# Hybrid token mixer: delta rule, spatial gate, Fourier branch, merged output

A Trainium2 kernel in Tile, and a series of changes to it. Each change is traced through the code, then its result is given.

The kernel projects 2176 tokens (2048 sample, 128 prompt) through `w_in`, runs three branches, and merges them with gates before an output projection and a normalisation. Matrices are held as fp16 high and low parts scaled by powers of two; `wlist` fixes the order in which `weight_step` reads, scales and splits the weights, and `getw` hands them out by position. `token_sums` writes sums and differences of the token quadrants to the DRAM tensors `sD`, and `last_merge` loads them back over `XQ` so that the last gate product needs fewer matmuls. TensorE accumulates in PSUM banks, ScalarE and VectorE evacuate and split, GpSimd adds and multiplies, and DMAs carry intermediates through DRAM. Tile's tracking of tile accesses and of pool slots orders all of it.

## The inputs

The reference program's inputs, by name, type and shape:

~~~text
x_prompt: float32 [1, 128, 1024]
x_sample: float32 [1, 2048, 1024]
state_delta: float32 [1, 1, 2, 4, 128, 128]
c: float32 [1, 1024]
c_ctx: float32 [1024]
ln_g: float32 [1, 1024]
w_ada: float32 [1, 1024, 3072]
b_ada: float32 [1, 3072]
w_in: float32 [1, 1024, 7696]
conv_w: float32 [1, 3, 1536]
a_log: float32 [1, 2, 4]
dt_bias: float32 [1, 2, 4]
o_norm_g: float32 [1, 128]
sgu_norm_g: float32 [1, 512]
w_spatial: float32 [1, 4, 128, 128]
b_spatial: float32 [1, 4, 128]
w_branch: float32 [1, 3, 512, 1024]
w_out: float32 [1, 1024, 1024]
final_g: float32 [1024]
~~~

## The kernel

This version passes the check below. Parts that the changes do not touch are left out, as marked.

~~~python
import math
from contextlib import ExitStack
import numpy as np
import concourse.bass as bass
import concourse.tile as tile
from concourse import mybir
from concourse._compat import with_exitstack
F32 = mybir.dt.float32
F16 = mybir.dt.float16
I32 = mybir.dt.int32
BF16 = mybir.dt.bfloat16
AF = mybir.ActivationFunctionType
ALU = mybir.AluOpType
PSUM = bass.MemoryType.PSUM
DRAM = bass.MemoryType.DRAM
AX = mybir.AxisListType
P = 128
D = 1024
KT = 8
NS = 2048
NP = 128
NTOK = NS + NP
NCH = NTOK // P
H = 4
WB = 512
EPS = 1e-6
C_QKV, C_BD, C_ZA, C_U, C_V, C_ZB, C_XC, C_ZC, C_G = 0, 1536, 1552, 2064, 2576, 3088, 3600, 4112, 4624
QUOTA = 1.6
SCAN = 1.3
MT = 0.015
XB = 4
AD = (0, 2, 4, 6)
CQ = 545
FS = 4096.0
OW = [(0, 1), (1, 3), (3, 6), (6, 8)]
TBS = [(0, 512), (512, 512), (1024, 512), (1536, 512), (2048, 128)]
_CONSTS = [
    ("ident", P), ("ones", P), ("tri_f", P), ("tri_b", P), ("neg_f", P), ("neg_b", P),
    ("m1f", 2), ("m1b", 2), ("m2f", 1), ("m2b", 1), ("bm", 4),
    ("dft2", P), ("dftcs", 2 * P), ("dftms", P), ("dfth", P),
    ("rc", P), ("rms", P), ("rmc", P), ("rxa", P), ("rxb", P),
]
_COFF = {}
_n = 0
# ... lines 45 to 47 left out
_CW = _n
_CF = _COFF["dft2"][0]
def _const_array():
# ... lines 51 to 69 left out
    f = np.zeros((64, 64))
    for n_, (kind, k) in enumerate(planes):
        ang = 2 * np.pi * (c * k % 64) / 64
        f[:, n_] = (np.cos(ang) if kind == "c" else np.sin(ang)) / 8.0
# ... lines 74 to 85 left out
    def bd(ms):
        m = np.zeros((P, P))
        for n_, x in enumerate(ms):
            m[n_ * 32:(n_ + 1) * 32, n_ * 32:(n_ + 1) * 32] = x
        return m
# ... lines 91 to 99 left out
def hybrid_flow_kernel(ctx: ExitStack, tc: tile.TileContext, x_prompt, x_sample, state_delta, c, c_ctx, ln_g, w_ada,
# ... lines 101 to 103 left out
    V, A, G, PE, SY = nc.vector, nc.scalar, nc.gpsimd, nc.tensor, nc.sync
    uid, rot = [0], [0]
    def nm(s):
        uid[0] += 1
        return f"{s}_{uid[0]}"
    def pool(stack, name, bufs, **kw):
        return stack.enter_context(tc.tile_pool(name=name, bufs=bufs, **kw))
    def sb(pl, shape, tag, dt=F32, bufs=None):
        kw = {} if bufs is None else {"bufs": bufs}
        return pl.tile(list(shape), dt, tag=tag, name=nm(tag), **kw)
# ... lines 114 to 122 left out
    def bank(pl, shape, tag="b"):
        if pl is ps_d:
            rot[0] += 1
            pl = ps_d[rot[0] % 3]
        return pl.tile(list(shape), F32, tag=tag, name=nm(tag))
    def dram(name, shape, dt=F32):
        return drp.tile(list(shape), dt, tag=name, name=name)
# ... lines 130 to 133 left out
    K = {n_: cst[:, a:b] for n_, (a, b) in _COFF.items() if b <= _CF}
# ... lines 135 to 139 left out
    def mm(out, l, r, start=True, stop=True):
        PE.matmul(out, l, r, start=start, stop=stop)
    def mm3(out, l, r):
        mm(out, l[0], r[0], True, False)
        mm(out, l[0], r[1], False, False)
        mm(out, l[1], r[0], False, True)
    def rsqrt(out, ss, mul, w):
        V.tensor_scalar(out, ss, mul, EPS, ALU.mult, ALU.add)
        G.tensor_tensor(out, out, mhalf.to_broadcast([P, w]), ALU.pow)
    def widened(ss, pl, tag):
        sb16 = sb(pl, [P, 1], tag + "b", BF16)
        V.tensor_copy(sb16, ss)
        return sb16
    def scales(ss, pl, tag, sb16=None):
        ps = bank(ps_x, [P, 1])
        mm(ps, ones16, widened(ss, pl, tag) if sb16 is None else sb16)
        t = sb(pl, [P, 4], tag)
        V.tensor_copy(t[:, 0:1], ps)
        h = t[:, 3:4].bitcast(I32)
        V.tensor_scalar(h, t[:, 0:1].bitcast(I32), 24, None, ALU.logical_shift_right)
        V.tensor_scalar(t[:, 1:2].bitcast(I32), h, -8388608.0, 204.0 * 8388608, ALU.mult, ALU.add)
        V.tensor_scalar(t[:, 2:3].bitcast(I32), h, 8388608.0, 50.0 * 8388608, ALU.mult, ALU.add)
        return t[:, 1:2], t[:, 2:3]
    def load_w(src, nkt, cols=P, hi=None, lo=None, tag="w", bufs=5):
        return convert(read_w(src, nkt, cols, tag), nkt, cols, hi, lo, tag, bufs)
    def read_w(src, nkt, cols=P, tag="w"):
        st = sb(wp, [P, nkt, cols], "wst" if cols == P else tag + "st", bufs=2 if cols == P else 1)
        SY.dma_start(st, src.rearrange("(k p) c -> p k c", p=P))
        return st
    def converting(w, st, nkt, cols=P, hi=None, lo=None, tag="w", bufs=5):
        wpool = bwp[0] if tag == "b" else wp
        if tag == "z":
            hi, lo = [sb(p0p, [P, nkt, cols], n_, F16, bufs=4) for n_ in ("zhi", "zlo")]
        if tag == "v":
            hi, lo = [t[:, vfilled[0]] for t in v4]
            vfilled[0] += 1
        w.hi = sb(wpool, [P, nkt, cols], tag + "hi", F16, bufs=bufs) if hi is None else hi
        w.lo = sb(wpool, [P, nkt, cols], tag + "lo", F16, bufs=bufs) if lo is None else lo
        ss = sb(wp, [P, 1], "wss", bufs=4)
        A.activation(w.lo, st, AF.Square, accum_out=ss)
        yield
        sb16 = widened(ss, wp, "wsc")
        if wnext[0] < 11:
            yield
        if wnext[0] < 16:
            s, inv = scales(None, wp, "wsc", sb16)
        else:
            with tc.high_priority():
                s, inv = scales(None, wp, "wsc", sb16)
        w.inv = sb(wp, [P, 1], "winv", bufs=10)
        V.tensor_mul(w.inv, inv, isx)
        yield
        A.activation(w.hi, st, AF.Copy, scale=s)
        V.scalar_tensor_tensor(w.lo, st, s, w.hi, ALU.mult, ALU.subtract)
    def convert(st, nkt, *args, **kw):
        w = _W()
        for _ in converting(w, st, nkt, *args, **kw):
            pass
        return w
    XQ = [[sb(xnp, [P, 2, 4, 1024], f"x{a}{b}", F16) for b in range(2)] for a in range(2)]
    xpr = sb(xnp, [P, 2, KT, NP], "xp", F16)
    def x_at(k, t0, tn):
        if t0 >= NS:
            return [xpr[:, l, k, t0 - NS:t0 - NS + tn] for l in range(2)]
        return [XQ[t0 // 1024][k // 4][:, l, k % 4, t0 % 1024:t0 % 1024 + tn] for l in range(2)]
    def x_all(t0, tn):
        return [x_at(k, t0, tn) for k in range(KT)]
    def gemm_T(ps, w, rhs, k0=0, start=True, stop=True):
        for i, (h, l) in enumerate(rhs):
            k = k0 + i
            mm(ps, w.hi[:, k, :], h, start and i == 0, False)
            mm(ps, w.hi[:, k, :], l, False, False)
            mm(ps, w.lo[:, k, :], h, False, stop and i == len(rhs) - 1)
            if k % 2:
                pace.part(h.shape[-1] / 400)
    def gemm_N(ps, lhs, w, c0, n):
        for k, (h, l) in enumerate(lhs):
            mm(ps, h, w.hi[:, k, c0:c0 + n], k == 0, False)
            mm(ps, h, w.lo[:, k, c0:c0 + n], False, False)
            mm(ps, l, w.hi[:, k, c0:c0 + n], False, k == KT - 1)
    w_in_, w_ada_, b_ada_ = w_in[0], w_ada[0], b_ada[0]
    xs_, xp_ = x_sample[0], x_prompt[0]
    def xrows(t0, n):
        return xs_[t0:t0 + n, :] if t0 < NS else xp_[t0 - NS:t0 - NS + n, :]
    wlist = []
    for c0 in [C_ZA + g * P for g in range(4)]:
        wlist.append((w_in_[:, c0:c0 + P], KT, "z", 4))
    for c0 in ([C_QKV + i * P for i in range(12)] + [C_V + g * P for g in range(4)]
               + [x_ + g * P for g in range(4) for x_ in (C_U, C_ZB)] + [x_ + g * P for g in range(4) for x_ in (C_XC, C_ZC)]):
        wlist.append((w_in_[:, c0:c0 + P], KT, "v" if C_V <= c0 < C_V + WB else "w", 4))
    gw_ = lambda n, db: w_in_[:, C_G + n * D + db * P:C_G + n * D + (db + 1) * P]
    bw_ = lambda n, db: (w_branch[0, n][:, db * P:(db + 1) * P], 4, "b", 2)
    for n in (1, 2):
        for db in range(KT):
            wlist += [(gw_(n, db), KT, "w", 4), bw_(n, db)]
    for j in range(4):
        wlist += [(gw_(0, j), KT, "w", 4), bw_(0, j)]
    wlist += [(gw_(0, 4 + j), 4, ("t2", j), 4) for j in range(4)]
    for j in range(4):
        wlist += [(gw_(0, 4 + j), KT, ("t1", j), 4), bw_(0, 4 + j)]
    for j in range(4):
        outs = [(w_out[0][:, i * P:(i + 1) * P], KT, "o", i) for i in range(KT)]
        wlist += [(gw_(0, 4 + j), KT, ("t3", j), 4)] + outs[OW[j][0]:OW[j][1]] + [bw_(0, 4 + j), bw_(0, j)]
    TS = [i for i, e in enumerate(wlist) if isinstance(e[2], tuple)]
    taux = {}
    def read_aux(i):
        if i in TS and i not in taux:
            kind, j = wlist[i][2]
            t_ = sb(upp[0], [P, KT, P], "wax", bufs=2)
            n_ = KT if kind == "t3" else 4
            SY.dma_start(t_[:, 0:n_], gw_(0, j)[0:n_ * P].rearrange("(k p) c -> p k c", p=P))
            taux[i] = t_
    upp, wout = [], []
    def summed(i, st):
        kind, ax = wlist[i][2][0], taux[i]
        a, b = st[:, 0:4], st[:, 4:8]
        if kind == "t1":
            G.tensor_tensor(a, a, ax[:, 0:4], ALU.subtract)
            return st
        if kind == "t2":
            G.tensor_tensor(b, b, a, ALU.subtract)
            G.tensor_tensor(b, b, ax[:, 0:4], ALU.add)
            return b
        G.tensor_tensor(ax[:, 4:8], ax[:, 4:8], ax[:, 0:4], ALU.subtract)
        G.tensor_tensor(a, b, a, ALU.subtract)
        G.tensor_tensor(b, ax[:, 4:8], a, ALU.subtract)
        return st
    v4, vfilled = [], [0]
    goal = [0]
    wdone, wnext, wread, wlate, bwp, wsteps = [], [0], [], [0], [], []
    def read_next():
        i = len(wread)
        if i < len(wlist):
            src, nkt, tag, bufs = wlist[i]
            sums_ = i in TS
            if sum((q in TS) == sums_ for q in range(len(wdone) - len(wsteps), i)) > 1:
                return
            if sums_:
                st = sb(upp[0], [P, KT, P], "wtx", bufs=2)
                SY.dma_start(st, src.rearrange("(k p) c -> p k c", p=P))
                wread.append(st)
            else:
                wread.append(read_w(src, nkt))
            if i > TS[0]:
                read_next()
    def begin():
        i = len(wdone)
        if i >= goal[0] or (wlist[i][2] == "b" and not bwp):
            return False
        if len(wread) == i:
            read_next()
        wdone.append(_W())
        if i in TS:
            wsteps.append(converting_sum(i))
        elif wlist[i][2] == "o":
            cs = slice(wlist[i][3] * P, (wlist[i][3] + 1) * P)
            wsteps.append(converting(wdone[i], wread[i], KT, hi=wout[0][:, :, cs], lo=wout[1][:, :, cs]))
        else:
            wsteps.append(converting(wdone[i], wread[i], wlist[i][1], tag=wlist[i][2], bufs=wlist[i][3]))
        return True
    def converting_sum(i):
        read_aux(i)
        st = summed(i, wread[i])
        yield
        nx = [q for q in TS if q > i]
        if nx:
            read_aux(nx[0])
        yield from converting(wdone[i], st, wlist[i][1], tag="w", bufs=4)
    def weight_step():
        if wlate[0] > 0:
            wlate[0] -= 1
            if wlate[0] == 0:
                read_next()
        if wsteps or begin():
            if next(wsteps[0], 1):
                wsteps.pop(0)
                wlate[0] = 2
    def fetch(upto):
        goal[0] = max(goal[0], min(upto, len(wlist)))
    def getw(n=1, ahead=0):
        i = wnext[0]
        wnext[0] += n
        fetch(i + n)
        while len(wdone) - len(wsteps) < i + n:
            weight_step()
        fetch(i + n + ahead)
        r = wdone[i:i + n]
        return r[0] if n == 1 else r
    def ahead(n):
        fetch(wnext[0] + n)
    class Pace:
        def __init__(self):
            self.gen, self.acc, self.quota, self.fine, self.given = None, 0.0, 1.0, False, 0.0
        def start(self, gen, quota):
            self.gen, self.acc, self.quota = gen, 0.0, quota
        def part(self, us):
            if self.fine:
                self.given += us
                self.steps(us)
        def tick(self, us):
            weight_step()
            self.steps(us - self.given)
            self.given = 0.0
        def steps(self, us):
            self.acc += us
            while self.gen is not None and self.acc >= self.quota:
                self.acc -= self.quota
                if next(self.gen, 0) == 0:
                    self.gen = None
        def drain(self):
            while self.gen is not None:
                if next(self.gen, 0) == 0:
                    self.gen = None
# ... lines 353 to 364 left out
    NPRM = 65
    prm = sb(p0p, [NPRM, P], "prm", bufs=1)
    pc = sb(cp, [P, NPRM], "pc")
    def columns():
        SY.dma_start(prm[0:8, :], ln_g.rearrange("o (k p) -> (o k) p", p=P))
        SY.dma_start(prm[8:44, :], conv_w[0].rearrange("t (k p) -> (t k) p", p=P))
        SY.dma_start(prm[44:48, :], sgu_norm_g.rearrange("o (k p) -> (o k) p", p=P))
        SY.dma_start(prm[48:49, :], o_norm_g)
        SY.dma_start(prm[49:65, :], b_ada[0, 0:2 * D].rearrange("(k p) -> k p", p=P))
        pp = bank(ps_x, [P, NPRM])
        PE.transpose(pp, prm, ident[:NPRM, :NPRM])
        V.tensor_copy(pc, pp)
# ... lines 377 to 383 left out
    def ada_sum(acc, st, ks, fresh=True):
        for g in range(2):
            for i, k in enumerate(ks):
                if i == 0 and fresh:
                    V.tensor_scalar(acc[:, g, :], st[:, i, :], scT[:, k, g:g + 1], None, ALU.mult)
                else:
                    V.scalar_tensor_tensor(acc[:, g, :], st[:, i, :], scT[:, k, g:g + 1], acc[:, g, :], ALU.mult, ALU.add)
    pa = bank(ps_x, [P, 16, 2])
    xts = {}
    def load_x(t0, tn):
        xt = sb(p0p, [P, tn // P, D], "xt")
        SY.dma_start(xt, xrows(t0, tn).rearrange("(j p) d -> p j d", p=P))
        xts[t0] = xt
# ... lines 397 to 475 left out
    def h3(ap):
        return ap.rearrange("p (h x) -> p h x", h=H)
    LP = NTOK + 4
# ... lines 479 to 495 left out
    def decays():
# ... lines 497 to 513 left out
        NH = 2 * NCH * H
# ... lines 515 to 544 left out
        HN = NH // 2
        for d, tri in ((0, "tri_f"), (1, "tri_b")):
            mm(pg[:, 0, d * HN:(d + 1) * HN], K[tri], flat(gg)[:, d * HN:(d + 1) * HN])
        mm(pg[:, 1, :], ones, flat(gg))
        gam = e0.rearrange("p (d c h) -> p d c h", d=2, h=H)
        V.tensor_copy(flat(gam), pg[:, 0, :])
        A.activation(flat(eg), flat(gam), AF.Exp)
        A.activation(flat(egl), pg[:, 1, :], AF.Exp)
        V.tensor_tensor(flat(ed), pg[:, 1, :], flat(gam), ALU.subtract)
        A.activation(flat(ed), flat(ed), AF.Exp)
        V.tensor_scalar(flat(ed), flat(ed), FS, None, ALU.mult)
        V.tensor_scalar(flat(neg), flat(eg), -1.0 / FS, None, ALU.mult)
        yield 1
        gamR = dram("gamR", [2, NCH * H, P])
        for d in range(2):
            pt = bank(ps_d, [HN, P])
            PE.transpose(pt, flat(gam)[:, d * HN:(d + 1) * HN], ident)
            gr = sb(a1p, [HN, P], "gr", bufs=1)
            V.tensor_copy(gr, pt)
            SY.dma_start(gamR[d], gr)
        negs = cst[:, _COFF["neg_f"][0]:_COFF["neg_b"][1]].rearrange("p (d o i) -> p d o i", d=2, o=1).to_broadcast([P, 2, H, P])
        def rows_of(t):
            if t % 5 in (0, 1):
                row = sb(dq, [P, 2, WB], "dc", bufs=2)
            elif t % 5 == 2:
                row = sb(dq, [P, 1024], "E").rearrange("p (d x) -> p d x", d=2)
            else:
                if t % 5 == 3:
                    xb[0] = sb(dq, [P, 2048], "XB")
                row = xb[0][:, (t % 5 - 3) * 1024:(t % 5 - 2) * 1024].rearrange("p (d x) -> p d x", d=2)
            row = row.rearrange("p d (h i) -> p d h i", h=H)
            for d in range(2):
                SY.dma_start(row[:, d], gamR[d, t * H:(t + 1) * H, :].rearrange("h (o i) -> o h i", o=1).to_broadcast([P, H, P]))
            return row
        def flush(t, row):
            A.activation(row, row, AF.Exp)
            dlast[0] = A.dma_start(decD[t], row.rearrange("p d h i -> p d (h i)"))
        xb = [None]
        ready = [rows_of(t) for t in range(3)]
        yield 1
        last = None
        for t in range(NCH):
            if t + 3 < NCH:
                ready.append(rows_of(t + 3))
            row = ready[t]
            g4 = gam[:, :, t, :].rearrange("p d (h o) -> p d h o", o=1).to_broadcast([P, 2, H, P])
            V.tensor_tensor(row, row, g4, ALU.subtract)
            V.tensor_tensor(row, row, negs, ALU.min)
            yield 1
            if last is not None:
                flush(*last)
            last = (t, row)
            yield 1
        flush(*last)
        yield 1
    sD = [dram(f"xs{i}", [P, 2, 4, 1024], F16) for i in range(4)]
    def token_sums():
        owed = []
        def pair_out(i, v, k, tb, lo):
            o = sb(ep, [P, WB], "st", bufs=3).bitcast(F16).rearrange("p (l t) -> p l t", l=2)
            A.copy(o[:, 0, :], v)
            lo.tensor_tensor(o[:, 1, :], v, o[:, 0, :], ALU.subtract)
            if owed:
                SY.dma_start(*owed.pop())
            owed.append((sD[i][:, :, k, tb:tb + 512], o))
        def whole(k, t0):
            t_ = sb(ep, [P, 512], "sg", bufs=4)
            h_, l_ = x_at(k, t0, 512)
            G.tensor_tensor(t_, h_, l_, ALU.add)
            return t_
        for tb in (0, 512):
            for k in range(4):
                x21, x22 = whole(k, tb), whole(4 + k, tb)
                V.tensor_tensor(x22, x21, x22, ALU.add)
                pair_out(0, x22, k, tb, V)
                yield 1
                x11 = whole(k, 1024 + tb)
                G.tensor_tensor(x21, x11, x21, ALU.subtract)
                pair_out(2, x21, k, tb, V)
                yield 1
                V.tensor_tensor(x11, x22, x11, ALU.subtract)
                pair_out(1, x11, k, tb, V)
                yield 1
                x12 = whole(4 + k, 1024 + tb)
                V.tensor_tensor(x12, x12, x11, ALU.subtract)
                pair_out(3, x12, k, tb, G)
                yield 1
        SY.dma_start(*owed.pop())
    sums = token_sums()
    flip, dlast = [0], [None]
    pace.start(decays(), 1.2)
    for ct in range(12):
        w = getw(1, 2 if ct < 6 else min(4, 15 - ct))
        for half in range(1):
            raw = sb(a1p, [P, LP], "raw")
            G.memset(raw[:, 0:1], 0.0)
            G.memset(raw[:, NS + 1:NS + 3], 0.0)
            G.memset(raw[:, LP - 1:LP], 0.0)
            for t0, tn in TBS:
                flip[0] ^= 1
                ps = bank(ps_d if flip[0] else ps_mm, [P, tn])
                gemm_T(ps, w, x_all(t0, tn))
                o = t0 + 1 if t0 < NS else t0 + 3
                with tc.high_priority():
                    A.activation(raw[:, o:o + tn], ps, AF.Copy, scale=w.inv)
                pace.tick(tn / 100)
            y = sb(a1p, [P, LP - 2], "cy")
            V.tensor_scalar(y, raw[:, 0:LP - 2], convw(0, ct), None, ALU.mult)
            V.scalar_tensor_tensor(y, raw[:, 1:LP - 1], convw(1, ct), y, ALU.mult, ALU.add)
            V.scalar_tensor_tensor(y, raw[:, 2:LP], convw(2, ct), y, ALU.mult, ALU.add)
            for c0 in range(0, LP - 2, CQ):
                c1 = min(c0 + CQ, LP - 2)
                A.activation(raw[:, 1 + c0:1 + c1], y[:, c0:c1], AF.Sigmoid)
                G.tensor_tensor(y[:, c0:c1], y[:, c0:c1], raw[:, 1 + c0:1 + c1], ALU.mult)
            G.dma_start(qkvD[ct], y)
            if ct < 4 or ct > 7:
                A.activation(raw[:, 1:LP - 1], y, AF.Square, accum_out=vqs[:, ct:ct + 1])
    wsn = sb(ep, [P, WB], "st", bufs=3).rearrange("p (g q) -> p g q", g=4)
    SY.dma_start(wsn, w_spatial[0].rearrange("g p q -> p g q"))
    pace.drain()
    with tc.issue_after(dlast[0].ins):
        for _ in sums:
            pass
    a1.close()
    kTD = [dram(f"kT{t}", [P, 2, WB], F16) for t in range(NCH)]
    qTD = [dram(f"qT{t}", [P, 2, WB], F16) for t in range(NCH)]
    kvD = [dram(f"kv{t}", [P, 2, WB]) for t in range(NCH)]
    nD = [[dram(f"n{d}_{t}", [P, 2, WB], F16) for t in range(NCH)] for d in range(2)]
    qkD = [[dram(f"qk{d}_{t}", [P, 2, WB], F16) for t in range(NCH)] for d in range(2)]
    ofD = [dram(f"of{t}", [P, WB]) for t in range(NCH)]
    obD = [dram(f"br{n}", [4, P, NTOK]) for n in range(3)]
    oss = [sb(cp, [P, 20], f"oss{n}") for n in range(3)]
    GROUPS = [[16], list(range(0, 4)), list(range(4, 8)), list(range(8, 12)), list(range(12, 16))]
    ndD = [dram(f"nd{g}", [2, len(ts), H, P, 32]) for g, ts in enumerate(GROUPS)]
    eD = [dram(f"ei{g}", [2, 32, len(ts), H * 512], F16) for g, ts in enumerate(GROUPS)]
    hs = lambda h: slice(h * P, (h + 1) * P)
    def chunk_off(t):
        return t * P if t < 16 else NS + 2
    def bc(col, n):
        return col.rearrange("p (h o) -> p h o", o=1).to_broadcast([P, H, n])
    d2 = pool(dl, "dqc", 1, side="right")
    def rows(part, t):
        x = sb(d2, [P, H, P], "kq" if part else "qr", bufs=3 if part else 2)
        SY.dma_start(x, qkvD[part * 4:part * 4 + 4, :, chunk_off(t):chunk_off(t) + P].rearrange("h p t -> p h t"))
        return x
    owed = []
    def late(dst, src):
        if owed:
            SY.dma_start(*owed.pop())
        if dst is not None:
            owed.append((dst, src))
    def prep(g, ci, t, nxt, held):
        tok = sb(dq, [P, 2, WB], "tok")
        ss = sb(dq, [P, 2, H], "ss2", bufs=2)
        cur = dict(held)
        def turned(part):
            ps = bank(ps_d, [P, WB])
            for h in range(H):
                PE.transpose(ps[:, hs(h)], cur[part][:, h, :], ident)
            return ps
        def norm(ps, i):
            sq = sb(dq, [P, WB], "sq")
            for h in range(H):
                A.activation(sq[:, hs(h)], ps[:, hs(h)], AF.Square, accum_out=ss[:, i, h:h + 1])
            V.tensor_scalar(ss[:, i, :], ss[:, i, :], EPS, None, ALU.add)
            G.tensor_tensor(ss[:, i, :], ss[:, i, :], mhalf.to_broadcast([P, H]), ALU.pow)
        def more(key, make):
            if nxt is not None:
                held[key] = make()
# ... lines 714 to 729 left out
        T = sb(d2, [P, 2, WB], "T", F16)
# ... lines 731 to 769 left out
    def decay_rows(t):
        dc = sb(dq, [P, 2, WB], "dc", bufs=2)
        SY.dma_start(dc, decD[t])
        return dc
    def base_inverse(g):
        nt = len(GROUPS[g])
        nb = 16 * nt
        XB = sb(dq, [P, 2048], "XB")
        X, tmp = XB[:, 0:1024], XB[:, 1024:2048]
        E = sb(dq, [P, 1024], "E")
# ... lines 780 to 808 left out
    def zeroed(cols, tag):
        t = sb(dq, [P, cols], tag, F16)
        G.memset(t, 0.0)
        return t
    def level(d, t):
# ... lines 814 to 833 left out
        ES = Ef.rearrange("p (h b l w c) -> p h b l w c", h=H, b=4, l=2, w=2)
# ... lines 835 to 869 left out
        yield R16
        def negated(hi, lo, src):
            A.activation(hi, src, AF.Copy, scale=-1.0 / FS)
            V.scalar_tensor_tensor(lo, src, -1.0 / FS, hi, ALU.mult, ALU.subtract)
# ... lines 874 to 880 left out
        Q = q_hi[0]
# ... lines 882 to 894 left out
    pair = lambda t_, h: (t_[:, 0, hs(h)], t_[:, 1, hs(h)])
    def split(t_, src, scale=1.0):
        A.activation(t_[:, 0, :], src, AF.Copy, scale=scale)
        V.scalar_tensor_tensor(t_[:, 1, :], src, scale, t_[:, 0, :], ALU.mult, ALU.subtract)
# ... lines 899 to 920 left out
    def scan():
# ... lines 922 to 937 left out
        R = next(lev)
# ... lines 939 to 948 left out
        for i_, (d, s_, t) in enumerate(order):
            if s_ == 0:
                S = S16 = None
# ... lines 952 to 1095 left out
    def silu_unit(ti, w):
        t0, tn = TBS[ti]
        ps = bank(ps_mm, [P, tn])
        gemm_T(ps, w, x_all(t0, tn))
        sg = sb(ep, [P, tn], "sg", bufs=4)
        with tc.high_priority():
            A.activation(sg, ps, AF.Sigmoid, scale=w.inv)
        with tc.high_priority():
            V.scalar_tensor_tensor(sg, ps, w.inv, sg, ALU.mult, ALU.mult)
        return sg
    def gate_unit(n, g, ti, w, src, sg=None):
        t0, tn = TBS[ti]
        own = sg is None
        if own:
            sg = silu_unit(ti, w)
        o = sb(ep, [P, tn], "st", bufs=3)
        G.tensor_tensor(o, sg, src, ALU.mult)
        A.activation(sg, o, AF.Square, accum_out=oss[n][:, g * 5 + ti:g * 5 + ti + 1])
        G.dma_start(obD[n][g, :, t0:t0 + tn], o)
        pace.tick(tn / 100 if own else 0.2)
# ... lines 1116 to 1129 left out
    def spatial(t, vn):
        vs = sb(bp, [P, 4, P], "vs", bufs=4)
        ps = bank(ps_x, [P, 4, P])
        for g in range(4):
            mm(ps[:, g, :], vn[:, g, :], wsT[:, g, :])
        for g in range(4):
            V.scalar_tensor_tensor(vs[:, g, :], ps[:, g, :], sgug(g), bsp[:, g, :], ALU.mult, ALU.add)
        vout.append((t, vs))
    def vstore():
        t, vs = vout.pop(0)
        SY.dma_start(vsD[:, :, t * P:(t + 1) * P].rearrange("g p t -> p g t"), vs)
# ... lines 1141 to 1201 left out
            def columns_of(q, xc):
                if q < 16:
                    ps = bank(ps_x, [P, 4, 64, 2])
                    for i in range(4):
                        mm(ps[:, i].rearrange("p a b -> p (a b)"), xc[:, i, :], K["dft2"])
                    V.tensor_copy(Y1[:, :, 2 * q:2 * q + 8].rearrange("p k (t r) -> p t k r", r=2), ps)
                    return None
                ps = bank(ps_x, [P, 2 * P])
                mm(ps, xc[:, 0, :], K["dftcs"])
                yp = sb(fp, [P, 4, P], "xc", bufs=2).rearrange("p a b -> p (a b)")[:, 0:2 * P]
                V.tensor_copy(yp, ps)
                return yp
# ... lines 1214 to 1229 left out
            def rows_in(q4):
                ps = bank(ps_x, [P, 4, P])
                for qq in range(4):
                    pl = q4 * 4 + qq
                    mm(ps[:, qq, :], Y1[:, pl * 4:pl * 4 + 4, :].rearrange("p a r -> p (a r)"), K["dfth"])
                X2 = X2s[q4 % 2]
                A.copy(X2[:, :, 0, 0:65], ps[:, :, 0:65])
                V.tensor_copy(X2[:, :, 0, 127:64:-1], ps[:, :, 1:64])
                A.copy(X2[:, :, 1, 1:64], ps[:, :, 65:P])
                V.tensor_scalar(X2[:, :, 1, 127:64:-1], ps[:, :, 65:P], -1.0, None, ALU.mult)
                return X2
# ... lines 1241 to 1277 left out
    HALVES = [(0, 1024, TBS[0:2]), (1024, 1152, TBS[2:])]
# ... lines 1279 to 1282 left out
    def o_all(t0, tn):
        return [(o16[:, 0, g, t0:t0 + tn], o16[:, 1, g, t0:t0 + tn]) for g in range(4)]
    def branch_scale(n, cols):
        ss = sb(ep, [P, 1], "bss2")
        V.tensor_reduce(ss, oss[n][:, 0:cols], AX.X, ALU.add)
        return scales(ss, ep, "bsc")
    def branch_block(n, s, t0, tn):
        for g in range(4):
            st = sb(ep, [P, tn], "st", bufs=3)
            SY.dma_start(st, obD[n][g, :, t0:t0 + tn])
            yield
            A.activation(o16[:, 0, g, t0:t0 + tn], st, AF.Copy, scale=s)
            V.scalar_tensor_tensor(o16[:, 1, g, t0:t0 + tn], st, s, o16[:, 0, g, t0:t0 + tn], ALU.mult, ALU.subtract)
    def merge(n, first, inv, each=None, halves=HALVES, mid=None, then=None):
        steps, sinv = iter(()), None
        for db in range(KT):
# ... lines 1299 to 1306 left out
            for h0, hn, tbs in halves:
# ... lines 1308 to 1339 left out
                if mid is not None and db == KT - 1:
                    mid(h0)
        for _ in steps:
            pass
        return sinv
    gateD = dram("gate", [2, D])
    def gate_rows():
        for blk in range(4):
            cs = slice(2 * D + blk * 256, 2 * D + (blk + 1) * 256)
            acc = sb(ep, [P, 512], "sg", bufs=4).rearrange("p (g c) -> p g c", g=2)
            for k0 in range(0, KT, 4):
                st = sb(wp, [P, 4, 256], "wst", bufs=2)
                SY.dma_start(st, w_ada_[k0 * P:(k0 + 4) * P, cs].rearrange("(k p) c -> p k c", p=P))
                yield 1
# ... lines 1354 to 1365 left out
    def finish_delta(db):
        if db == KT - 1:
            pace.drain()
    inv_ = merge(2, False, inv_, finish_delta, then=(0, 17))
    cs_.close()
    up = pool(ctx, "up", 1, side="right")
    upp.append(up)
    orp = pool(ctx, "orp", 1, side="right")
    whi, wlo = [XQ[1][i].rearrange("p l k t -> p (l k t)").rearrange("p (k c) -> p k c", k=KT) for i in range(2)]
    winv = sb(orp, [P, KT], "winv8")
    wout.extend([whi, wlo])
    def out_prep(t, mt, pair_):
        SY.dma_start(mt, mD[:, :, t * P:(t + 1) * P].rearrange("k p t -> p k t"))
        mh, ml = [pair_.bitcast(F16)[:, i * 1024:(i + 1) * 1024] for i in range(2)]
        flat = mt.rearrange("p k t -> p (k t)")
        ss = sb(orp, [P, 1], "mss", bufs=2)
        with tc.high_priority():
            A.activation(ml, flat, AF.Square, accum_out=ss)
            s, inv = scales(ss, orp, "msc")
            A.activation(mh, flat, AF.Copy, scale=s)
            V.scalar_tensor_tensor(ml, flat, s, mh, ALU.mult, ALU.subtract)
        pre.append([x_.rearrange("p (k t) -> p k t", k=KT) for x_ in (mh, ml)] + [inv])
    def out_inv_w(j):
        for i in range(*OW[j]):
            V.tensor_mul(winv[:, i:i + 1], getw(1, 3).inv, sx)
    def out_inv(e):
        inv8 = sb(orp, [P, KT], "inv8", bufs=6)
        V.tensor_scalar(inv8, winv, e[2], None, ALU.mult)
        e[2] = inv8
    pre, gp, slots = [], [], []
    def half_gate(i):
        t = sb(ep, [P, 512], "st", bufs=3)
        SY.dma_start(t, gateD[1:2, i * 512:(i + 1) * 512].to_broadcast([P, 512]))
        gp.append(t)
    def scale_gate(out, src, inv):
        k = inv.shape[-1]
        G.tensor_tensor(out.rearrange("p (k x) -> p k x", k=k), src.rearrange("p (k x) -> p k x", k=k),
                        inv.rearrange("p (k o) -> p k o", o=1).to_broadcast([P, k, P]), ALU.mult)
    order = [16] + list(range(8, 16)) + list(range(8))
    def last_merge(n, inv):
        (A21, A22), (A11, A12) = XQ
        T1_, T2_ = [(1024, 512), (1536, 512), (NS, NP)], [(0, 512), (512, 512)]
        U = [sb(up, [P, 1152], f"u2{j}") for j in range(4)]
        M5 = [sb(up, [P, 1024], f"m5{j}") for j in range(4)]
        nkc = lambda t_, o, tn: [(t_[:, 0, k, o:o + tn], t_[:, 1, k, o:o + tn]) for k in range(4)]
        pr = lambda k0: [(xpr[:, 0, k0 + k, :], xpr[:, 1, k0 + k, :]) for k in range(4)]
        at1 = lambda t_, t0, tn: nkc(t_, t0 - 1024, tn)
        rows = {}
        def work(k=1):
            for _ in range(k):
                weight_step()
        def row(db, h0, hn):
            t_ = sb(big, [P, hn], "mrow", bufs=2)
            SY.dma_start(t_, mD[db][:, h0:h0 + hn])
            return t_
        def scaled(bw):
            binv = sb(ep, [P, 2], "binv4", bufs=4)
            V.tensor_mul(binv[:, 0:1], inv, bw.inv)
            V.tensor_mul(binv[:, 1:2], binv[:, 0:1], sx)
            return binv[:, 1:2]
        def product(bw, bi, sg, mr, t0, tn):
            ps = bank(ps_d, [P, tn])
            gemm_T(ps, bw, o_all(t0, tn))
            with tc.high_priority():
                V.scalar_tensor_tensor(sg, ps, bi, sg, ALU.mult, ALU.mult)
            G.tensor_tensor(mr, mr, sg, ALU.add)
            work()
        def plus(dst, ps, sc_, other):
            with tc.high_priority():
                V.scalar_tensor_tensor(dst, ps, sc_, other, ALU.mult, ALU.add)
        def shut(src, ps, w):
            sg = sb(ep, list(ps.shape), "sg", bufs=4)
            plus(sg, ps, w.inv, src)
            with tc.high_priority():
                A.activation(sg, sg, AF.Sigmoid)
            return sg
        SY.dma_start(A21, sD[1])
        for j in range(4):
            w, bw = getw(2, 2)
            bi, mr = scaled(bw), row(j, 1024, 1152)
            for t0, tn in T1_:
                ps = bank(ps_mm, [P, tn])
# ... lines 1448 to 1460 left out
        for j in range(4):
# ... lines 1462 to 1464 left out
            for t0, tn in T1_:
# ... lines 1466 to 1469 left out
                work(2)
            next(gates, 0)
            if j == 0:
                SY.dma_start(A11, sD[0])
                SY.dma_start(A12, sD[3])
        for _ in gates:
            pass
        for k in range(0, 4, 2):
            t_ = [sb(ep, [P, 2, NP], "sg", bufs=4) for _ in range(2)]
            for q in range(2):
                G.tensor_tensor(t_[q], xpr[:, 0, 4 * q + k:4 * q + k + 2], xpr[:, 1, 4 * q + k:4 * q + k + 2], ALU.add)
            G.tensor_tensor(t_[0], t_[0], t_[1], ALU.add)
            A.copy(xpr[:, 0, 4 + k:6 + k], t_[0])
            G.tensor_tensor(xpr[:, 1, 4 + k:6 + k], t_[0], xpr[:, 0, 4 + k:6 + k], ALU.subtract)
        for j in range(4):
            w, bw = getw(2, 2)
            bi, mr = scaled(bw), row(4 + j, 1024, 1152)
            for t0, tn in T1_[:2]:
                ps = bank(ps_mm, [P, tn])
                gemm_T(ps, w, at1(A11, t0, tn))
                o_ = slice(t0 - 1024, t0 - 1024 + tn)
                plus(M5[j][:, o_], ps, w.inv, U[j][:, o_])
                work(2)
            if j == 0:
                SY.dma_start(A21, sD[2])
            next(gates, 0)
            for t0, tn in T1_:
                ps = bank(ps_mm, [P, tn])
                gemm_T(ps, w, at1(A12, t0, tn) if t0 < NS else pr(4), 4)
                sg = shut((M5 if t0 < NS else U)[j][:, t0 - 1024:t0 - 1024 + tn], ps, w)
                work()
                product(bw, bi, sg, mr[:, t0 - 1024:t0 - 1024 + tn], t0, tn)
            next(gates, 0)
            G.dma_start(mD[4 + j][:, 1024:NTOK], mr)
        for j in range(4):
            w = getw(1, 5)
            m2 = row(4 + j, 0, 1024)
            s2, s1 = [], []
            for t0, tn in T2_:
                ps = bank(ps_mm, [P, tn])
                gemm_T(ps, w, nkc(A21, t0, tn))
                s2.append(shut(M5[j][:, t0:t0 + tn], ps, w))
                u_ = U[j][:, t0:t0 + tn]
                plus(u_, ps, w.inv, u_)
                work(3)
            out_inv_w(j)
            b2, b1 = getw(2, 5)
            i2, i1 = scaled(b2), scaled(b1)
            for i, (t0, tn) in enumerate(T2_):
                ps = bank(ps_mm, [P, tn])
                gemm_T(ps, w, nkc(A22, t0, tn), 4)
                s1.append(shut(U[j][:, t0:t0 + tn], ps, w))
                work(3)
                product(b2, i2, s2[i], m2[:, t0:t0 + tn], t0, tn)
                work(2)
                if j == 3 and i == 0:
                    slots.extend(M5[:3] + [sb(up, [P, KT, P], "wtx", bufs=2).rearrange("p k t -> p (k t)") for _ in range(2)])
                    for q, t in enumerate(order[:5]):
                        mt = U[q][:, 0:1024].rearrange("p (k t) -> p k t", k=KT) if q < 3 else sb(up, [P, KT, P], "wax", bufs=2)
                        out_prep(t, mt, slots[q])
            G.dma_start(mD[4 + j][:, 0:1024], m2)
            next(gates, 0)
            m1 = row(j, 0, 1024)
            for i, (t0, tn) in enumerate(T2_):
                if j == 3 and i == 1:
                    for e in pre:
                        out_inv(e)
                    for q in range(2):
                        half_gate(q)
                        scale_gate(gp[q], gp[q], pre[0][2][:, 4 * q:4 * q + 4])
                product(b1, i1, s1[i], m1[:, t0:t0 + tn], t0, tn)
                work(3)
            G.dma_start(mD[j][:, 0:1024], m1)
            next(gates, 0)
    last_merge(0, inv_)
    ms_.close()
    wo = _W()
    wo.hi, wo.lo = whi, wlo
    op = pool(ctx, "op", 2)
    gb = sb(op, [P, D], "gb", bufs=1)
# ... lines 1550 to 1553 left out
    for i_, t in enumerate(order):
        mh, ml, inv8 = pre[i_]
        xr = sb(op, [P, D], "xr")
        SY.dma_start(xr, xrows(t * P, P))
        hh = sb(op, [P, D], "hh")
        if i_:
            gt = sb(op, [P, D], "gt")
            scale_gate(gt, gb, inv8)
        for i in range(2):
            cs = slice(i * 512, (i + 1) * 512)
            ps = bank(ps_mm, [P, 512])
            gemm_N(ps, [(mh[:, k, :], ml[:, k, :]) for k in range(KT)], wo, i * 512, 512)
            dst, gc = (hh[:, cs], gt[:, cs]) if i_ else (gp[i], gp[i])
            with tc.high_priority():
                V.tensor_tensor(dst, ps, gc, ALU.mult)
            (V if i_ == 16 else G).tensor_tensor(hh[:, cs], dst, xr[:, cs], ALU.add)
            if i_ == 16:
                A.activation(xr[:, cs], hh[:, cs], AF.Square, accum_out=part[:, i:i + 1])
        if i_ < 12:
            out_prep(order[i_ + 5], sb(op, [P, KT, P], "mt"), slots[i_ % 5])
            out_inv(pre[-1])
        ss2 = sb(op, [P, 1], "hss")
        if i_ == 16:
            G.tensor_tensor(ss2, part[:, 0:1], part[:, 1:2], ALU.add)
        else:
            A.activation(xr, hh, AF.Square, accum_out=ss2)
        rsqrt(ss2, ss2, 1.0 / D, 1)
        for cs in ([slice(0, 512), slice(512, D)] if i_ == 16 else [slice(0, D)]):
            V.scalar_tensor_tensor(hh[:, cs], hh[:, cs], ss2, fg[:, cs], ALU.mult, ALU.mult)
            SY.dma_start(y_sample[0, t * P:(t + 1) * P, cs] if t < 16 else y_prompt[0, :, cs], hh[:, cs])
_INS = ['x_prompt', 'x_sample', 'state_delta', 'c', 'c_ctx', 'ln_g', 'w_ada', 'b_ada', 'w_in', 'conv_w', 'a_log',
        'dt_bias', 'o_norm_g', 'sgu_norm_g', 'w_spatial', 'b_spatial', 'w_branch', 'w_out', 'final_g']
_OUTS = [((1, NP, D), 'float32'), ((1, NS, D), 'float32'), ((1, 1, 2, H, P, P), 'float32')]
def kernel(**inputs):
# ... lines 1588 to 1594 left out
    for name in _INS + ["consts"]:
        a = _const_array() if name == "consts" else _np.ascontiguousarray(inputs[name])
        arrays[f"in_{name}_dram"] = a
        args.append(nc.dram_tensor(f"in_{name}_dram", a.shape, _mybir.dt.from_np(a.dtype), kind="ExternalInput").ap())
    for i, (shape, dtype) in enumerate(_OUTS):
        dt = _mybir.dt.from_np(_np.dtype(dtype))
        args.append(nc.dram_tensor(f"out_{i}_dram", shape, dt, kind="ExternalOutput").ap())
    with _tile.TileContext(nc, schedule_with_timeline_sim=True) as tc:
        hybrid_flow_kernel(tc, *args)
    r = _run(nc, [arrays], core_ids=[0])
    return tuple(r.results[0][f"out_{i}_dram"] for i in range(len(_OUTS)))
~~~

## The check

Each version is built for the chip and then run in the instruction-level simulator with its race detector on. The run must end, and the outputs must be finite and agree with the reference within bounds. A version can fail by a data race (a PSUM bank conflict among them), a semaphore race, a deadlock, NaN or inf, wrong values, a read of memory that it has not written, or a refusal by the build. The simulator fills memory that was never written with NaN and refuses most reads of bytes that still belong to an earlier tile. Tile gives a tile its slot at its first write; tiles of one tag take their slots in the order in which the code first writes them, while other ready work may be reordered; a deadlock over slots is found when the kernel is built.

## Change 1, to the kernel above

~~~diff
--- before.py
+++ after.py
@@ -32,7 +32,6 @@
 AD = (0, 2, 4, 6)
 CQ = 545
 FS = 4096.0
-OW = [(0, 1), (1, 3), (3, 6), (6, 8)]
 TBS = [(0, 512), (512, 512), (1024, 512), (1536, 512), (2048, 128)]
 _CONSTS = [
     ("ident", P), ("ones", P), ("tri_f", P), ("tri_b", P), ("neg_f", P), ("neg_b", P),
@@ -181,11 +180,7 @@
         sb16 = widened(ss, wp, "wsc")
         if wnext[0] < 11:
             yield
-        if wnext[0] < 16:
-            s, inv = scales(None, wp, "wsc", sb16)
-        else:
-            with tc.high_priority():
-                s, inv = scales(None, wp, "wsc", sb16)
+        s, inv = scales(None, wp, "wsc", sb16)
         w.inv = sb(wp, [P, 1], "winv", bufs=10)
         V.tensor_mul(w.inv, inv, isx)
         yield
@@ -238,8 +233,8 @@
     for j in range(4):
         wlist += [(gw_(0, 4 + j), KT, ("t1", j), 4), bw_(0, 4 + j)]
     for j in range(4):
-        outs = [(w_out[0][:, i * P:(i + 1) * P], KT, "o", i) for i in range(KT)]
-        wlist += [(gw_(0, 4 + j), KT, ("t3", j), 4)] + outs[OW[j][0]:OW[j][1]] + [bw_(0, 4 + j), bw_(0, j)]
+        wlist += [(gw_(0, 4 + j), KT, ("t3", j), 4), bw_(0, 4 + j), bw_(0, j)]
+        wlist += [(w_out[0][:, i * P:(i + 1) * P], KT, "o", i) for i in (2 * j, 2 * j + 1)]
     TS = [i for i, e in enumerate(wlist) if isinstance(e[2], tuple)]
     taux = {}
     def read_aux(i):
@@ -578,7 +573,7 @@
             return row
         def flush(t, row):
             A.activation(row, row, AF.Exp)
-            dlast[0] = A.dma_start(decD[t], row.rearrange("p d h i -> p d (h i)"))
+            A.dma_start(decD[t], row.rearrange("p d h i -> p d (h i)"))
         xb = [None]
         ready = [rows_of(t) for t in range(3)]
         yield 1
@@ -631,7 +626,7 @@
                 yield 1
         SY.dma_start(*owed.pop())
     sums = token_sums()
-    flip, dlast = [0], [None]
+    flip = [0]
     pace.start(decays(), 1.2)
     for ct in range(12):
         w = getw(1, 2 if ct < 6 else min(4, 15 - ct))
@@ -648,6 +643,8 @@
                 with tc.high_priority():
                     A.activation(raw[:, o:o + tn], ps, AF.Copy, scale=w.inv)
                 pace.tick(tn / 100)
+                if ct > 1 and tn == 512:
+                    next(sums, None)
             y = sb(a1p, [P, LP - 2], "cy")
             V.tensor_scalar(y, raw[:, 0:LP - 2], convw(0, ct), None, ALU.mult)
             V.scalar_tensor_tensor(y, raw[:, 1:LP - 1], convw(1, ct), y, ALU.mult, ALU.add)
@@ -662,9 +659,6 @@
     wsn = sb(ep, [P, WB], "st", bufs=3).rearrange("p (g q) -> p g q", g=4)
     SY.dma_start(wsn, w_spatial[0].rearrange("g p q -> p g q"))
     pace.drain()
-    with tc.issue_after(dlast[0].ins):
-        for _ in sums:
-            pass
     a1.close()
     kTD = [dram(f"kT{t}", [P, 2, WB], F16) for t in range(NCH)]
     qTD = [dram(f"qT{t}", [P, 2, WB], F16) for t in range(NCH)]
@@ -1385,9 +1379,6 @@
             A.activation(mh, flat, AF.Copy, scale=s)
             V.scalar_tensor_tensor(ml, flat, s, mh, ALU.mult, ALU.subtract)
         pre.append([x_.rearrange("p (k t) -> p k t", k=KT) for x_ in (mh, ml)] + [inv])
-    def out_inv_w(j):
-        for i in range(*OW[j]):
-            V.tensor_mul(winv[:, i:i + 1], getw(1, 3).inv, sx)
     def out_inv(e):
         inv8 = sb(orp, [P, KT], "inv8", bufs=6)
         V.tensor_scalar(inv8, winv, e[2], None, ALU.mult)
@@ -1502,7 +1493,8 @@
             next(gates, 0)
             G.dma_start(mD[4 + j][:, 1024:NTOK], mr)
         for j in range(4):
-            w = getw(1, 5)
+            w, b2, b1 = getw(3, 5)
+            i2, i1 = scaled(b2), scaled(b1)
             m2 = row(4 + j, 0, 1024)
             s2, s1 = [], []
             for t0, tn in T2_:
@@ -1512,9 +1504,6 @@
                 u_ = U[j][:, t0:t0 + tn]
                 plus(u_, ps, w.inv, u_)
                 work(3)
-            out_inv_w(j)
-            b2, b1 = getw(2, 5)
-            i2, i1 = scaled(b2), scaled(b1)
             for i, (t0, tn) in enumerate(T2_):
                 ps = bank(ps_mm, [P, tn])
                 gemm_T(ps, w, nkc(A22, t0, tn), 4)
@@ -1529,6 +1518,8 @@
                         out_prep(t, mt, slots[q])
             G.dma_start(mD[4 + j][:, 0:1024], m2)
             next(gates, 0)
+            for i in (2 * j, 2 * j + 1):
+                V.tensor_mul(winv[:, i:i + 1], getw().inv, sx)
             m1 = row(j, 0, 1024)
             for i, (t0, tn) in enumerate(T2_):
                 if j == 3 and i == 1:
~~~

The change advances `token_sums` inside the projection loop instead of after `pace.drain()`, places the "o" weights after each pair of branch weights in `wlist`, and drops a high-priority block. Two things are to be checked: whether the calls of `next(sums, None)` exhaust the generator, final `owed` store included, and whether every `getw` in `last_merge` takes entries in `wlist` order.

`token_sums` passes through 2 values of `tb`, 4 of `k` and 4 yields each, so it stops 32 times and ends on the 33rd advance. `TBS` has four blocks of 512 tokens and `ct > 1` leaves ten values of `ct`, which gives 40 calls. Each `pair_out` after the first emits the store appended before it. The 32nd store waits in `owed` until the 33rd call, at the first block of `ct` 10, reaches `SY.dma_start(*owed.pop())`; the other seven calls return the default. All 32 pieces of `sD` are stored ahead of `last_merge` in code order, and Tile makes the loads wait for them.

Each final step of `wlist` lists five entries: "t3", `bw_(0, 4 + j)`, `bw_(0, j)` and "o" entries `2 * j` and `2 * j + 1`. `getw(3, 5)` takes the first three as `w, b2, b1`. The two later `getw()` calls take the "o" entries, and their `inv` fills the `winv` columns of the same numbers. Five taken against five listed keeps all four steps aligned.

Verdict: it passes the check.

Result: the version passed the check.

## Change 2, on top of change 1

~~~diff
--- before.py
+++ after.py
@@ -240,7 +240,7 @@
     def read_aux(i):
         if i in TS and i not in taux:
             kind, j = wlist[i][2]
-            t_ = sb(upp[0], [P, KT, P], "wax", bufs=2)
+            t_ = sb(upp[0], [P, KT, P], "wax", bufs=1)
             n_ = KT if kind == "t3" else 4
             SY.dma_start(t_[:, 0:n_], gw_(0, j)[0:n_ * P].rearrange("(k p) c -> p k c", p=P))
             taux[i] = t_
@@ -263,20 +263,9 @@
     goal = [0]
     wdone, wnext, wread, wlate, bwp, wsteps = [], [0], [], [0], [], []
     def read_next():
-        i = len(wread)
-        if i < len(wlist):
-            src, nkt, tag, bufs = wlist[i]
-            sums_ = i in TS
-            if sum((q in TS) == sums_ for q in range(len(wdone) - len(wsteps), i)) > 1:
-                return
-            if sums_:
-                st = sb(upp[0], [P, KT, P], "wtx", bufs=2)
-                SY.dma_start(st, src.rearrange("(k p) c -> p k c", p=P))
-                wread.append(st)
-            else:
-                wread.append(read_w(src, nkt))
-            if i > TS[0]:
-                read_next()
+        if len(wread) < min(len(wdone) - len(wsteps) + 2, len(wlist)):
+            src, nkt, tag, bufs = wlist[len(wread)]
+            wread.append(read_w(src, KT if isinstance(tag, tuple) else nkt))
     def begin():
         i = len(wdone)
         if i >= goal[0] or (wlist[i][2] == "b" and not bwp):
@@ -1368,26 +1357,36 @@
     whi, wlo = [XQ[1][i].rearrange("p l k t -> p (l k t)").rearrange("p (k c) -> p k c", k=KT) for i in range(2)]
     winv = sb(orp, [P, KT], "winv8")
     wout.extend([whi, wlo])
-    def out_prep(t, mt, pair_):
+    def out_prep(t, pl, tag, hl=None):
+        mt = sb(pl, [P, KT, P], tag, bufs=2)
         SY.dma_start(mt, mD[:, :, t * P:(t + 1) * P].rearrange("k p t -> p k t"))
-        mh, ml = [pair_.bitcast(F16)[:, i * 1024:(i + 1) * 1024] for i in range(2)]
-        flat = mt.rearrange("p k t -> p (k t)")
+        if hl is None:
+            mh = sb(orp, [P, KT, P], "mh", F16, bufs=3)
+            ml = sb(orp, [P, KT, P], "ml", F16, bufs=3)
+        else:
+            mh = sb(wp, [P, KT, P], "whi", F16, bufs=4)
+            ml = sb(wp, [P, KT, P], "wlo", F16, bufs=4)
         ss = sb(orp, [P, 1], "mss", bufs=2)
         with tc.high_priority():
-            A.activation(ml, flat, AF.Square, accum_out=ss)
+            A.activation(ml, mt, AF.Square, accum_out=ss)
             s, inv = scales(ss, orp, "msc")
-            A.activation(mh, flat, AF.Copy, scale=s)
-            V.scalar_tensor_tensor(ml, flat, s, mh, ALU.mult, ALU.subtract)
-        pre.append([x_.rearrange("p (k t) -> p k t", k=KT) for x_ in (mh, ml)] + [inv])
-    def out_inv(e):
+            A.activation(mh, mt, AF.Copy, scale=s)
+            V.scalar_tensor_tensor(ml, mt, s, mh, ALU.mult, ALU.subtract)
         inv8 = sb(orp, [P, KT], "inv8", bufs=6)
-        V.tensor_scalar(inv8, winv, e[2], None, ALU.mult)
-        e[2] = inv8
-    pre, gp, slots = [], [], []
+        V.tensor_scalar(inv8, winv, inv, None, ALU.mult)
+        return mh, ml, inv8
+    pre, gp = [], []
     def half_gate(i):
         t = sb(ep, [P, 512], "st", bufs=3)
         SY.dma_start(t, gateD[1:2, i * 512:(i + 1) * 512].to_broadcast([P, 512]))
         gp.append(t)
+    def ahead_out(h0):
+        if h0:
+            for i, t in enumerate(order[:5]):
+                pre.append(out_prep(t, *((wp, "wst") if i % 3 else (big, "mrow")), None if i < 3 else wp))
+            for i in range(2):
+                half_gate(i)
+                scale_gate(gp[i], gp[i], pre[0][2][:, 4 * i:4 * i + 4])
     def scale_gate(out, src, inv):
         k = inv.shape[-1]
         G.tensor_tensor(out.rearrange("p (k x) -> p k x", k=k), src.rearrange("p (k x) -> p k x", k=k),
@@ -1511,11 +1510,6 @@
                 work(3)
                 product(b2, i2, s2[i], m2[:, t0:t0 + tn], t0, tn)
                 work(2)
-                if j == 3 and i == 0:
-                    slots.extend(M5[:3] + [sb(up, [P, KT, P], "wtx", bufs=2).rearrange("p k t -> p (k t)") for _ in range(2)])
-                    for q, t in enumerate(order[:5]):
-                        mt = U[q][:, 0:1024].rearrange("p (k t) -> p k t", k=KT) if q < 3 else sb(up, [P, KT, P], "wax", bufs=2)
-                        out_prep(t, mt, slots[q])
             G.dma_start(mD[4 + j][:, 0:1024], m2)
             next(gates, 0)
             for i in (2 * j, 2 * j + 1):
@@ -1523,11 +1517,7 @@
             m1 = row(j, 0, 1024)
             for i, (t0, tn) in enumerate(T2_):
                 if j == 3 and i == 1:
-                    for e in pre:
-                        out_inv(e)
-                    for q in range(2):
-                        half_gate(q)
-                        scale_gate(gp[q], gp[q], pre[0][2][:, 4 * q:4 * q + 4])
+                    ahead_out(1)
                 product(b1, i1, s1[i], m1[:, t0:t0 + tn], t0, tn)
                 work(3)
             G.dma_start(mD[j][:, 0:1024], m1)
@@ -1561,8 +1551,7 @@
             if i_ == 16:
                 A.activation(xr[:, cs], hh[:, cs], AF.Square, accum_out=part[:, i:i + 1])
         if i_ < 12:
-            out_prep(order[i_ + 5], sb(op, [P, KT, P], "mt"), slots[i_ % 5])
-            out_inv(pre[-1])
+            pre.append(out_prep(order[i_ + 5], op, "mt"))
         ss2 = sb(op, [P, 1], "hss")
         if i_ == 16:
             G.tensor_tensor(ss2, part[:, 0:1], part[:, 1:2], ALU.add)
~~~

The change reads every weight through "wst" two entries ahead, gives "wax" one slot, and lets `out_prep` allocate its own staging and `mh`/`ml` tiles. Two things are to be checked: whether the three "mh" and "ml" slots can be recycled without a circular wait in the output loop, and whether each "wax" tile's last read precedes, in code order, the next one's load.

`ahead_out(1)` puts entries 0 to 2 of `pre` in the three "mh" and "ml" slots and entries 3 and 4 in "whi" and "wlo". Turn `i_` of the output loop prepares entry `i_ + 5` after its own `gemm_N` calls. Entries 5, 6 and 7 therefore take slots whose readers are already emitted. Entry 8, emitted in turn 3, needs the slot of entry 5, which is read in turn 5; from there on entry n waits for the `gemm_N` of entry n − 3.

That `gemm_N` needs its own pair, `wo` and a `ps_mm` bank, and nothing of entry n. Every wait points to a smaller entry number, and ready work of turns 4 and 5 may pass the held write, so no circle closes.

`converting_sum` emits `summed(i, wread[i])`, with every use of `taux[i]`, before its `yield`, and `read_aux(nx[0])` after it. `weight_step` advances only `wsteps[0]`, so two summations never interleave. Each load into the single "wax" slot follows the last use of the earlier tile and waits for its release.

Verdict: it passes the check.

Result: the version passed the check.

## Change 3, to the kernel above

~~~diff
--- before.py
+++ after.py
@@ -238,8 +238,8 @@
     for j in range(4):
         wlist += [(gw_(0, 4 + j), KT, ("t1", j), 4), bw_(0, 4 + j)]
     for j in range(4):
-        outs = [(w_out[0][:, i * P:(i + 1) * P], KT, "o", i) for i in range(KT)]
-        wlist += [(gw_(0, 4 + j), KT, ("t3", j), 4)] + outs[OW[j][0]:OW[j][1]] + [bw_(0, 4 + j), bw_(0, j)]
+        wlist += [(gw_(0, 4 + j), KT, ("t3", j), 4), bw_(0, 4 + j), bw_(0, j)]
+        wlist += [(w_out[0][:, i * P:(i + 1) * P], KT, "o", i) for i in (2 * j, 2 * j + 1)]
     TS = [i for i, e in enumerate(wlist) if isinstance(e[2], tuple)]
     taux = {}
     def read_aux(i):
~~~

The change moves the "o" entries of `wlist` behind the two branch weights of each final-merge step, two per step, and leaves the consuming code as it was. Two things are to be checked: whether `out_inv_w` and `getw(2, 5)` receive the kinds of weight they expect, and whether no conversion into `whi` or `wlo` overwrites `XQ[1]` data that a later `gemm_T` reads.

Each final step now lists "t3", `bw_(0, 4 + j)`, `bw_(0, j)`, then two "o" entries, and `getw` hands them out by position. At `j` 0, `w = getw(1, 5)` takes "t3". `OW[0]` is `(0, 1)`, so `out_inv_w` takes one entry, `bw_(0, 4)`, and its `inv` enters column 0 of `winv`. `getw(2, 5)` returns `bw_(0, 0)` as `b2` and "o" 0 as `b1`. At `j` 1, `w` is "o" 1. The steps take 4, 5, 6 and 5 entries, 20 in all, so no index runs out and the shapes still fit.

The last "t1" step's `getw(2, 2)` raises the goal only as far as `bw_(0, 4)`. Conversions into `whi` and `wlo` start in the final loop, after the last `gemm_T` on `A11` and `A12`, so the second place holds.

The first place decides. Tokens 0 to 1023 are merged with wrong matrices. All eight columns of `winv` come from "t3" or branch weights, and `inv8` carries those scales into every output chunk, the prompt's included.

Verdict: it gives wrong values.

Result: the version gave wrong values.

~~~text
output 0 (1, 128, 1024): relative error 3.939e-01 (under 2e-2 is asked for); farthest at (0, 84, 483): -11.911703109741211 for -6.578253269195557
output 1 (1, 2048, 1024): relative error 5.651e-01 (under 2e-2 is asked for); farthest at (0, 971, 280): 5.835251808166504 for -4.680545806884766
output 2 (1, 1, 2, 4, 128, 128): relative error 2.657e-06 (under 2e-2 is asked for); farthest at (0, 0, 1, 1, 83, 122): 1.4140928983688354 for 1.4141007661819458
~~~

## Change 4, on top of change 2

~~~diff
--- before.py
+++ after.py
@@ -632,8 +632,6 @@
                 with tc.high_priority():
                     A.activation(raw[:, o:o + tn], ps, AF.Copy, scale=w.inv)
                 pace.tick(tn / 100)
-                if ct > 1 and tn == 512:
-                    next(sums, None)
             y = sb(a1p, [P, LP - 2], "cy")
             V.tensor_scalar(y, raw[:, 0:LP - 2], convw(0, ct), None, ALU.mult)
             V.scalar_tensor_tensor(y, raw[:, 1:LP - 1], convw(1, ct), y, ALU.mult, ALU.add)
~~~

The change removes the two lines that advance the `sums` generator inside the projection loop over `ct`. Two things are to be checked: whether all four `sD` tensors are written before `last_merge` loads them into `A21`, `A11` and `A12`, and whether the "st" and "sg" slots of `ep` are still first written and released in an order that later users can follow.

`sums = token_sums()` creates a generator, and none of its body runs until something advances it. In the version it starts from, the deleted `next(sums, None)` did that; the loop `for _ in sums:` that the kernel above has behind `pace.drain()` is already gone there. The body holds the calls of `pair_out`, whose `owed` entries are the stores into `sD[i]`. Without an advance, none of the 32 pieces is stored.

`last_merge` opens its loads with `SY.dma_start(A21, sD[1])`. The loads of `sD[0]` and `sD[3]` come in its second loop and that of `sD[2]` in the "t1" loop, so `sD[1]` is met first. The transfer reads the whole `[P, 2, 4, 1024]` tensor, all of it memory that was never written, which the simulator fills with NaN. A chip would feed whatever the DRAM held into `gemm_T`.

The slots of `ep` give no trouble: the generator requests no "sg" or "st" tile, and `wsn` takes one of three "st" slots.

Verdict: it produces NaN or inf.

Result: the version produced NaN or inf.

~~~text
NonfiniteError: xs1_1437 has 1048576 nan elements, 100%
~~~

## Change 5, on top of change 1

~~~diff
--- before.py
+++ after.py
@@ -32,6 +32,7 @@
 AD = (0, 2, 4, 6)
 CQ = 545
 FS = 4096.0
+OW = [(0, 1), (1, 3), (3, 6), (6, 8)]
 TBS = [(0, 512), (512, 512), (1024, 512), (1536, 512), (2048, 128)]
 _CONSTS = [
     ("ident", P), ("ones", P), ("tri_f", P), ("tri_b", P), ("neg_f", P), ("neg_b", P),
@@ -643,7 +644,7 @@
                 with tc.high_priority():
                     A.activation(raw[:, o:o + tn], ps, AF.Copy, scale=w.inv)
                 pace.tick(tn / 100)
-                if ct > 1 and tn == 512:
+                if ct < 4 or ct > 8:
                     next(sums, None)
             y = sb(a1p, [P, LP - 2], "cy")
             V.tensor_scalar(y, raw[:, 0:LP - 2], convw(0, ct), None, ALU.mult)
~~~

The change advances `sums` after every token block of `ct` 0 to 3 and 9 to 11, rather than after 512-token blocks from `ct` 2, and restores the constant `OW`. Two things are to be checked: whether those calls carry `token_sums` past its last yield to the final `owed` store, and whether "sg" and "st" tiles held across the pause block no other first write.

The condition admits `ct` 0 to 3 and 9 to 11, seven values, and the call follows each of the five blocks of `TBS`, which gives 35 calls. `token_sums` has 2 × 4 × 4 = 32 yields and ends on the 33rd advance. Twenty advances fall in `ct` 0 to 3, five each in `ct` 9 and 10, and the 33rd is the third block of `ct` 11. It emits the last `owed` store; the remaining two calls return the default.

The long pause follows advance 20, the fourth yield of `tb` 512 and `k` 0. All accesses to that pass's `x21`, `x22`, `x11` and `x12` are then emitted, so the four "sg" slots free themselves without a later call. One of three "st" slots is still held, by the `o` whose store sits in `owed`. That store needs only `o`, already written, so a first write waiting for the slot waits for nothing that depends on it. `wsn` is first written after the loop, behind the final store. `OW` emits no instruction.

Verdict: it passes the check.

Result: the version passed the check.

## Change 6, on top of change 2

~~~diff
--- before.py
+++ after.py
@@ -240,7 +240,7 @@
     def read_aux(i):
         if i in TS and i not in taux:
             kind, j = wlist[i][2]
-            t_ = sb(upp[0], [P, KT, P], "wax", bufs=1)
+            t_ = sb(upp[0], [P, KT, P], "wax", bufs=2)
             n_ = KT if kind == "t3" else 4
             SY.dma_start(t_[:, 0:n_], gw_(0, j)[0:n_ * P].rearrange("(k p) c -> p k c", p=P))
             taux[i] = t_
@@ -263,9 +263,20 @@
     goal = [0]
     wdone, wnext, wread, wlate, bwp, wsteps = [], [0], [], [0], [], []
     def read_next():
-        if len(wread) < min(len(wdone) - len(wsteps) + 2, len(wlist)):
-            src, nkt, tag, bufs = wlist[len(wread)]
-            wread.append(read_w(src, KT if isinstance(tag, tuple) else nkt))
+        i = len(wread)
+        if i < len(wlist):
+            src, nkt, tag, bufs = wlist[i]
+            sums_ = i in TS
+            if sum((q in TS) == sums_ for q in range(len(wdone) - len(wsteps), i)) > 1:
+                return
+            if sums_:
+                st = sb(upp[0], [P, KT, P], "wtx", bufs=2)
+                SY.dma_start(st, src.rearrange("(k p) c -> p k c", p=P))
+                wread.append(st)
+            else:
+                wread.append(read_w(src, nkt))
+            if i > TS[0]:
+                read_next()
     def begin():
         i = len(wdone)
         if i >= goal[0] or (wlist[i][2] == "b" and not bwp):
@@ -1361,8 +1372,8 @@
         mt = sb(pl, [P, KT, P], tag, bufs=2)
         SY.dma_start(mt, mD[:, :, t * P:(t + 1) * P].rearrange("k p t -> p k t"))
         if hl is None:
-            mh = sb(orp, [P, KT, P], "mh", F16, bufs=3)
-            ml = sb(orp, [P, KT, P], "ml", F16, bufs=3)
+            mh, ml = mhl[nmh[0] % 3]
+            nmh[0] += 1
         else:
             mh = sb(wp, [P, KT, P], "whi", F16, bufs=4)
             ml = sb(wp, [P, KT, P], "wlo", F16, bufs=4)
@@ -1375,7 +1386,7 @@
         inv8 = sb(orp, [P, KT], "inv8", bufs=6)
         V.tensor_scalar(inv8, winv, inv, None, ALU.mult)
         return mh, ml, inv8
-    pre, gp = [], []
+    pre, gp, mhl, nmh = [], [], [], [0]
     def half_gate(i):
         t = sb(ep, [P, 512], "st", bufs=3)
         SY.dma_start(t, gateD[1:2, i * 512:(i + 1) * 512].to_broadcast([P, 512]))
@@ -1397,6 +1408,7 @@
         T1_, T2_ = [(1024, 512), (1536, 512), (NS, NP)], [(0, 512), (512, 512)]
         U = [sb(up, [P, 1152], f"u2{j}") for j in range(4)]
         M5 = [sb(up, [P, 1024], f"m5{j}") for j in range(4)]
+        mhl.extend([t_[:, 0:512].bitcast(F16).rearrange("p (k t) -> p k t", k=KT) for t_ in (U[i], M5[i])] for i in range(3))
         nkc = lambda t_, o, tn: [(t_[:, 0, k, o:o + tn], t_[:, 1, k, o:o + tn]) for k in range(4)]
         pr = lambda k0: [(xpr[:, 0, k0 + k, :], xpr[:, 1, k0 + k, :]) for k in range(4)]
         at1 = lambda t_, t0, tn: nkc(t_, t0 - 1024, tn)
~~~

The change restores separate "wtx" staging and two "wax" slots, and puts three rotating `mh`/`ml` pairs into the first columns of `U` and `M5`. Two things are to be checked: whether each `mhl` pair's `gemm_N` reads come, in code order, before the `out_prep` that rewrites the pair, and whether `U[0]` to `U[2]` and `M5[0]` to `M5[2]` are finished with when `ahead_out` runs.

`out_prep` with `hl` None takes `mhl[nmh[0] % 3]`. `ahead_out` puts entries 0, 1 and 2 of `pre` in pairs 0, 1 and 2, and entries 3 and 4 in "whi" and "wlo". Turn `i_` of the output loop prepares entry `i_ + 5` after its own `gemm_N`. Turns 0 to 2 put entries 5, 6 and 7 in pairs already read. In turn 3 `nmh[0]` is 6, so entry 8 goes to pair 0, which holds entry 5 until turn 5.

The pairs are views of standing tiles, so no slot release holds the write back; Tile keeps code order, the write in turn 3 and then the read in turn 5. `gemm_N` of turn 5 multiplies the rows of chunk `order[8]`, 15, for chunk 12, scaled by entry 5's `inv8`. Turns 5 to 13 each read entry n + 3, so nine sample chunks are wrong. Turn 0, the prompt, reads pair 0 in time.

The second place holds: `ahead_out(1)` runs at `j` 3, and the gates of that step use only `U[3]` and `M5[3]`.

Verdict: it gives wrong values.

Result: the version gave wrong values.

~~~text
output 0 (1, 128, 1024): relative error 1.234e-06 (under 2e-2 is asked for); farthest at (0, 123, 367): 1.198375940322876 for 1.1983870267868042
output 1 (1, 2048, 1024): relative error 8.616e-01 (under 2e-2 is asked for); farthest at (0, 249, 586): -6.625141620635986 for 7.495983600616455
output 2 (1, 1, 2, 4, 128, 128): relative error 2.498e-06 (under 2e-2 is asked for); farthest at (0, 0, 1, 1, 83, 122): 1.4140928983688354 for 1.4140989780426025
~~~

## Change 7, on top of change 5

~~~diff
--- before.py
+++ after.py
@@ -32,7 +32,6 @@
 AD = (0, 2, 4, 6)
 CQ = 545
 FS = 4096.0
-OW = [(0, 1), (1, 3), (3, 6), (6, 8)]
 TBS = [(0, 512), (512, 512), (1024, 512), (1536, 512), (2048, 128)]
 _CONSTS = [
     ("ident", P), ("ones", P), ("tri_f", P), ("tri_b", P), ("neg_f", P), ("neg_b", P),
@@ -181,7 +180,11 @@
         sb16 = widened(ss, wp, "wsc")
         if wnext[0] < 11:
             yield
-        s, inv = scales(None, wp, "wsc", sb16)
+        if wnext[0] < 16:
+            s, inv = scales(None, wp, "wsc", sb16)
+        else:
+            with tc.high_priority():
+                s, inv = scales(None, wp, "wsc", sb16)
         w.inv = sb(wp, [P, 1], "winv", bufs=10)
         V.tensor_mul(w.inv, inv, isx)
         yield
~~~

The change deletes the constant `OW` and wraps the `scales` call in `converting` in `tc.high_priority()` once `wnext[0]` reaches 16. Two things are to be checked: whether the raised priority leaves the `ps_x` bank and "wsc" tiles a slot order without a circular wait, and whether no remaining code reads `OW`.

`scales` emits one `mm` into a `ps_x` bank, a `V.tensor_copy` into the "wsc" tile and three `V.tensor_scalar` calls. The `mm` reads `ones16` and `sb16`; `widened` emits the write of `sb16` before the block, so priority cannot put the matmul ahead of it. The bank is released by the copy. The copy's "wsc" slot is released by an earlier conversion's `V.scalar_tensor_tensor(w.lo, st, s, w.hi, ...)`, emitted earlier because `weight_step` advances only `wsteps[0]`.

That earlier conversion can wait for a "whi" or "bhi" slot, freed by `gemm_T` on an older weight, which in `silu_unit` and `product` writes `ps_mm` and `ps_d` banks, not `ps_x`. Priority chooses among ready instructions; it adds no dependence, and tiles of one tag are still first written in code order. No link returns to the raised `mm`.

`OW` was read by `outs[OW[j][0]:OW[j][1]]` and by `out_inv_w`. In the version it starts from, `wlist` and `last_merge` both use `(2 * j, 2 * j + 1)` instead, so the deleted name has no reader there.

Verdict: it passes the check.

Result: the version passed the check.
